# A change to a kernel

A Trainium2 kernel in raw Bass. Each change is traced through the code before it is run; then its result is given, and at the end why.

## The inputs

From the reference program:

~~~python
D_MODEL = 1024
BATCH = 1
SEQ = 512
DEPTH = 2
CHUNK = 64
Q_BLOCK = 128
HEAD_DIM = 64
ROPE_THETA = 10000.0
EPS = 1e-6
A_HEADS = 8
A_LAT = 128
IDX_HEADS = 4
IDX_DIM = 64
TOPK_MAX = 256
B_HEADS = 4
B_VDIM = 2 * HEAD_DIM
C_GROUPS = 8
C_WIDTH = C_GROUPS * HEAD_DIM
SGU_BLOCK = 128
D_WIDTH = 512
CONV_W = 31
D_FF = 2816
PLE_DIM = 256
EVEN_SIZES = (A_HEADS * HEAD_DIM, HEAD_DIM, A_LAT, IDX_HEADS * IDX_DIM, IDX_DIM, IDX_HEADS,
              B_HEADS * 2 * HEAD_DIM, B_HEADS * 2 * HEAD_DIM, B_HEADS * B_VDIM)
EVEN_IN = sum(EVEN_SIZES)
EVEN_OUT = A_HEADS * HEAD_DIM + B_HEADS * B_VDIM
ODD_IN = 2 * C_WIDTH + 2 * D_WIDTH
ODD_OUT = C_WIDTH + D_WIDTH
N_EVEN = (DEPTH + 1) // 2
N_ODD = DEPTH // 2
_first_inputs = first_inputs
_narrow_inputs = first_inputs
EXPAND = 2
D_INNER = EXPAND * D_MODEL
N_MEM = 256
NEG = -1e30
BIG = 1e30
POOL_WINDOWS = (2, 4, 8, 16)
POOL_WIDTH = 3 * D_INNER // 8
POOL_GROUP = POOL_WIDTH // len(POOL_WINDOWS)
RET_HEADS = 4
def setup_inputs(seed=0):
    out = dict(first_inputs(seed))
    for name, value in second_inputs(seed + 1).items():
        if name != "x":
            out[name + "_2"] = value
    return out
def setup_inputs(seed=0):
    import zlib
    import numpy as np
    out = dict(_drawn_inputs(seed))
    spreads = {}
    factors = {'ple_g': 3.066,
     'mem_2': 8.0,
     'norm_g_2': 8.0,
     'mem_norm_g_2': 8.0,
     'rel_bias_2': 200.0,
     'ev_w_in_2': 8.0,
     'ev_pool_w_2': 8.0,
     'ev_pool_scale_2': 8.0,
     'ev_w_mem_kv_2': 8.0,
     'ev_w_out_2': 8.0,
     'od_w_in_2': 8.0,
     'od_cmp_pe_2': 8.0,
     'od_cmp_w1_2': 8.0,
     'od_cmp_b1_2': 168.401,
     'od_cmp_w2_2': 8.0,
     'od_w_mem_kv_2': 8.0,
     'od_w_out_2': 8.0}
    for name, (base, spread) in spreads.items():
        noise = np.random.default_rng([zlib.crc32(name.encode()), seed]).standard_normal(out[name].shape)
        drawn = base * np.exp(spread * noise) if base else spread * noise
        out[name] = __import__('jax').numpy.asarray(drawn.astype(out[name].dtype))
    for name, factor in factors.items():
        out[name] = (out[name] * factor).astype(out[name].dtype)
    return out
~~~

## The kernel

This version passes the check below. Parts that the changes do not touch are left out, as marked.

~~~python
from contextlib import ExitStack
import numpy as np
import concourse.bass as bass
from concourse import mybir
from concourse.alu_op_type import AluOpType as ALU
F32 = mybir.dt.float32
F32R = mybir.dt.float32r
I32 = mybir.dt.int32
ACT = mybir.ActivationFunctionType
P = 128
SEQ = 512
TT = SEQ // P
# ... lines 13 to 24 left out
NSA_H, NSA_G = 12, 2
NCMP = (SEQ - 32) // 16 + 1
BIASW = 512
SMALL = 18448
# ... lines 29 to 62 left out
def decay_tables():
    m, x = np.arange(P)[:, None], np.arange(SEQ)[None, :]
    out = []
    for h in range(RET_H):
        lg = np.log(1.0 - 2.0 ** (-5.0 - h))
        out.append(np.where(x >= m, np.exp(lg * np.maximum(x - m, 0)), 0.0))
# ... lines 69 to 82 left out
_at = 0
for _n, _a in CONSTS.items():
    CONST_AT[_n] = (_at, _a.shape[1])
    _at += _a.shape[1]
CONST_N = _at
def tiles(lo, n, w=P):
    return [(lo + i * w, w) for i in range(n)]
# ... lines 90 to 96 stand in the diff
O2 = dict(q=0, kc=1536, vc=1792, ks=2048, vs=2304, kw=2560, vw=2816, gl=3072, xq=3108, gate=3620)
EV_ROWS = (4, 5, 6, 7, 0, 1, 2, 3)
OD_ROWS = (0, 4, 5, 6, 7, 1, 2, 3)
# ... lines 100 to 112 stand in the diff
                             ("od_out", "od_w_out", 0, "rows", [tiles(0, KT)[i] for i in OD_ROWS])]
                continue
            first = PROJECT_AFTER + 1 if n == "ffn2" else FT
            plan += [(f"{n}_up{l}", (f"{n}_wg", f"{n}_wu"), l, "pair", tiles(0, FT)[:first])]
            if n == "ffn2":
                plan += [(f"ple_p{l}", "ple_wproj", l, "rows", tiles(0, 2)),
                         (f"ffn2_rest{l}", ("ffn2_wg", "ffn2_wu"), l, "pair", tiles(0, FT)[first:])]
            plan += [(f"{n}_down{l}", f"{n}_wd", l, "rows", tiles(0, FT))]
        plan += [(f"ple_g{l}", "ple_wgate", l, "cols", tiles(0, KT))]
    for l, (w, c, kv, wo) in enumerate((("ev_w_in_2", E2, "ev_w_mem_kv_2", "ev_w_out_2"),
                                        ("od_w_in_2", O2, "od_w_mem_kv_2", "od_w_out_2"))):
        plan += [(f"mk{l}", kv, 0, "cols", tiles(0, 4)), (f"mv{l}", kv, 0, "tcols", [[(512, 512)]]),
                 (f"xq{l}", w, 0, "cols", tiles(c["xq"], 4))]
        if l == 0:
            plan += [("za", w, 0, "cols", [tiles(c["za"], 6)[m] for m in ZA_ORDER]),
                     ("rqk", w, 0, "cols", tiles(c["rq"], 8)), ("rv", w, 0, "tcols", [[(c["rv"], 384)], [(c["rv"] + 384, 384)]]),
                     ("gate0", w, 0, "cols", tiles(c["gate"], 16)),
                     ("wo0", wo, 0, "rows", tiles(0, 16))]
        else:
            plan += [("kvc", w, 0, "cols", tiles(c["kc"], 4)),
                     ("nsaqk", w, 0, "cols", tiles(c["q"], 12) + tiles(c["ks"], 2) + tiles(c["kw"], 2)),
# ... lines 134 to 142 left out
        return sum(len(contraction_groups(sum(n for _, n in chunk))) for chunk in t)
# ... lines 144 to 161 left out
        at, _ = STREAM_AT[stage]
# ... lines 163 to 222 left out
        self.handle, self.base = handle, 0
    def at(self, n):
        return self.base + n
    def token(self, n=0):
        return self.handle, self.base + n
    def advance(self, n):
        self.base += n
class Stage:
    def __init__(self, nc):
        self.sync, self.gpsimd = (lambda f: f(nc.sync)), (lambda f: f(nc.gpsimd))
        self.scalar, self.tensor, self.vector = (lambda f: f(nc.scalar)), (lambda f: f(nc.tensor)), (lambda f: f(nc.vector))
    def __enter__(self):
        return self
    def __exit__(self, *_):
        return False
class Core:
    def __init__(self, nc, ctx, dram):
# ... lines 240 to 256 left out
        self.arena = sb("arena", [P, self.arena_n])
        self.ps = ctx.enter_context(nc.psum_tensor("ps", [P, 8, SEQ], F32))
# ... lines 259 to 272 left out
        self.stored = Signal(ctx.enter_context(nc.semaphore("stored")))
# ... lines 274 to 278 left out
        self.bank_read = [None] * 8
    def c(self, name):
        a, n = CONST_AT[name]
        return self.cst[:, a:a + n]
    def v(self, name, j=0, rows=P):
        a, _ = VEC_AT[name]
# ... lines 285 to 294 left out
    def bank(self, pe, b):
        if self.bank_read[b]:
            pe.wait_ge(*self.bank_read[b])
    def vlink(self, ins):
        s = self.s["vec_chain"]
        ins.then_inc(s.handle, 1)
        s.advance(1)
        self.nc.vector.wait_ge(s.handle, s.base)
# ... lines 303 to 316 left out
    def stream(self, sp, end=None):
        for token in self.early_after:
# ... lines 319 to 323 left out
        for dst, src, signal in self.late:
            sp.wait_ge(self.stored.handle, self.stored.at(0))
# ... lines 326 to 372 left out
def start(k, cos, sin):
# ... lines 374 to 379 left out
    small = k.at(SMALL, 16)
# ... lines 381 to 383 left out
    dots, lam_sum, lam_exp = s["lam_dots"], s["lam_sum"], s["lam_exp"]
    def tables(dve):
        dve.wait_ge(*loaded)
        nc.vector.tensor_tensor(small[:, 0:2], lams[:, 0:4:2], lams[:, 1:4:2], ALU.mult).then_inc(dots.handle, 1)
# ... lines 388 to 396 left out
    def copy(act):
        for j in range(2):
            act.wait_ge(product.handle, j + 1)
            nc.scalar.copy(frev[0:NSA_H, j * SEQ:(j + 1) * SEQ], k.ps[0:NSA_H, 6 + j, :]).then_inc(copied.handle, 1)
    def lam_product(pe):
        pe.wait_ge(dots.handle, 1)
        k.bank(pe, 6)
        nc.tensor.matmul(k.ps[:, 6, 0:2], k.c("ones"), small[:, 0:2], start=True, stop=True).then_inc(lam_sum.handle, 1)
        k.bank_read[6] = lam_exp.handle, 1
    def lam_power(act):
        act.wait_ge(lam_sum.handle, 1)
        nc.scalar.activation(small[:, 2:4], k.ps[:, 6, 0:2], ACT.Exp).then_inc(lam_exp.handle, 1)
# ... lines 409 to 412 left out
    def store(sp):
        sp.wait_ge(copied.handle, 2)
        sp.dma_start(k.dram["frev"], frev[0:NSA_H, :]).then_inc(k.stored.handle, 16)
        sp.wait_ge(k.stored.handle, k.stored.at(16))
        for p in range(0, P, P // COPIES):
            k.slabs_upto(sp, k.loaded + 1)
            sp.dma_start(k.dram["frev_copies"][p:p + P // COPIES],
                         bass.AP(k.dram["frev"].tensor, 0, [[0, P // COPIES], [FREV, NSA_H],
                                                            [1, TURN]])).then_inc(k.stored.handle, 16)
    with Stage(nc) as block:
        @block.sync
        def _(sp):
            sp.dma_start(k.vec[:, :], k.dram["vec"]).then_inc(s["vec_loaded"].handle, 16)
            for j in range(4):
                sp.dma_start(k.h[:, 2 * j:2 * j + 2, :], k.dram["x"][:, 2 * j:2 * j + 2, :]).then_inc(k.x_loaded[j], 16)
                if j < 2:
                    k.slabs_upto(sp, j + 1)
            sp.dma_start(k.cst[:, :], k.dram["cst"]).then_inc(s["cst_loaded"].handle, 16)
            k.stream(sp)
        @block.gpsimd
        def _(pool):
            k.low(pool)
        @block.scalar
        def _(act):
            act.wait_ge(s["vec_loaded"].handle, 16)
            for c in range(KT):
                act.wait_ge(k.x_loaded[c // 2], 16)
                feed.round(act, c)
                if c == 1:
                    k.high(act, 1)
                elif c == 3:
                    k.high(act, 2)
            k.all_high(act)
        @block.vector
        def _(dve):
            for c in range(KT):
                feed.rest(dve, c)
# ... lines 450 to 453 left out
        self.handle, self.base = signal.handle, signal.base
# ... lines 455 to 457 left out
    def token(self, n):
        return self.handle, self.base + n
# ... lines 460 to 487 left out
        k.bank_read[bank] = self.rooted.token(1)
# ... lines 489 to 500 left out
class Closing(Sums):
# ... lines 502 to 504 left out
        self.small = k.at(off + (KT + 3) * SEQ, 16)
# ... lines 506 to 517 left out
    def pairs(self, pool):
# ... lines 519 to 545 left out
            k.nc.vector.tensor_scalar(self.sq[:, 0, t * P:(t + 1) * P], k.c("ident"), self.small[:, 4 + t:5 + t], None,
                                      ALU.mult).then_inc(self.spread.handle, 1)
# ... lines 548 to 574 left out
        hi, lo = self.x(c)
# ... lines 576 to 578 left out
    def first_two(self, pe, slabs, done, bank=0, chunk=1):
# ... lines 580 to 601 left out
        self.k, self.src, self.n, self.written, self.bank = k, src, n, written, 0
# ... lines 603 to 649 left out
        self.k.bank_read[self.bank] = self.rooted.token()
# ... lines 651 to 657 left out
class Normalise:
# ... lines 659 to 663 left out
    def round(self, act, c):
        k, n = self.k, self.n
        act.wait_ge(self.raws.handle, self.raws.at(c + 1))
        k.nc.scalar.copy(k.x_hi[:, c, 0:n], self.raw[:, c % 2, 0:n]).then_inc(self.his.handle, 1)
# ... lines 668 to 700 left out
def dense_f(k, stage, widths, evacuate, n=SEQ, norm=None, meanwhile=None, paced=None, rests_by_vector=False):
# ... lines 702 to 708 left out
        def _(sp):
            k.stream(sp)
        @block.gpsimd
        def _(pool):
            if not rests_by_vector:
                k.low(pool)
# ... lines 715 to 742 left out
        def _(act):
            if norm:
                norm.act(act)
            for m, w in enumerate(widths):
                k.high(act, first + m + SPLIT)
                act.wait_ge(done.handle, done.at(m + 1))
                k.high(act, first + m + 1 + SPLIT)
                evacuate(m, k.ps[0:w, m % 8, 0:n]).then_inc(read.handle, 1)
        @block.vector
        def _(dve):
            if norm:
                norm.dve(dve)
            if meanwhile:
                meanwhile(dve, read)
    if norm:
        norm.close()
    tokens = [read.token(m + 1) for m in range(slabs)]
# ... lines 760 to 764 left out
def dense_t(k, stage, widths, evacuate, tts=TT, meanwhile=None, before=None, x=None):
# ... lines 766 to 778 left out
        def _(sp):
            k.stream(sp)
        @block.gpsimd
        def _(pool):
            k.low(pool)
# ... lines 784 to 805 left out
        def _(act):
            if before:
                before(act)
            for j, w in enumerate(widths):
                for t in range(tts):
                    u = j * tts + t
                    k.high(act, begin[j] + len(groups[j]) - 1 + SPLIT)
                    act.wait_ge(done.handle, done.at(u + 1))
                    if t == tts - 1:
                        k.high(act, begin[j] + len(groups[j]) + SPLIT)
                    evacuate(j, t, k.ps[:, u % 8, 0:w]).then_inc(read.handle, 1)
            k.all_high(act)
        if meanwhile:
            block.vector(meanwhile)
    tokens = [read.token(u + 1) for u in range(tts * len(widths))]
    for u, token in enumerate(tokens):
# ... lines 822 to 826 left out
def dense_gated(k, stage, widths, func, finish, scratch, following, aside=None):
    nc, s = k.nc, k.s
    first, slabs = STREAM_AT[stage]
    done, gate, read = s["product_done"], s["act_step"], s["evacuated"]
# ... lines 831 to 834 left out
    rows = following()
    with Stage(nc) as block:
        @block.sync
        def _(sp):
            k.stream(sp, end)
        @block.gpsimd
        def _(pool):
            k.low(pool, end=end)
        @block.tensor
        def _(pe):
            for m in range(n):
                w = widths[m]
                hi, lo = k.slab(pe, first + m, P)
                if m >= 8:
                    pe.wait_ge(gate.handle, gate.at(m - 7))
                else:
                    k.bank(pe, m)
                for c in range(KT):
                    ins = k.product(k.ps[0:w, m % 8, :], (hi[:, c, 0:w], lo[:, c, 0:w]),
                                    (k.x_hi[:, c, :], k.x_lo[:, c, :]), c == 0, c == KT - 1)
                ins.then_inc(done.handle, 1)
                if aside:
                    aside.step("pe", pe, m)
        @block.scalar
        def _(act):
            for m, w in enumerate(widths):
                k.high(act, first + m + SPLIT)
                if m == n - 1:
                    for i in range(2):
                        act.wait_ge(read.handle, read.at(i + 1))
                        rows.round(act, i)
                act.wait_ge(done.handle, done.at(m + 1))
                k.high(act, first + m + 1 + SPLIT)
                if m >= 4:
                    act.wait_ge(read.handle, read.at(m - 3))
                nc.scalar.activation(buf[0:w, m % 4, :], k.ps[0:w, m % 8, :], func).then_inc(gate.handle, 1)
                if aside:
                    aside.step("act", act, m)
        @block.vector
        def _(dve):
            for m, w in enumerate(widths):
                if m == n - 1:
                    for i in range(2):
                        rows.rest(dve, i)
                dve.wait_ge(gate.handle, gate.at(m + 1))
                finish(m, buf[0:w, m % 4, :]).then_inc(read.handle, 1)
                if aside:
                    aside.step("dve", dve, m)
# ... lines 883 to 887 left out
class Rows:
# ... lines 889 to 892 left out
        self.n, self.bank = len(heights), bank
# ... lines 894 to 900 left out
    def round(self, act, i):
        k, w = self.k, self.heights[i]
        k.nc.scalar.copy(k.r_hi[0:w, i % 2, :], self.x[0:w, self.order[i], :]).then_inc(self.his.handle, 1)
# ... lines 904 to 946 left out
    def dve(self, dve, begun=0):
# ... lines 948 to 974 left out
            def _(sp):
                k.stream(sp)
            @block.gpsimd
            def _(pool):
                k.low(pool, self.square)
# ... lines 980 to 982 left out
def rows_add(k, stage, x, heights, scale, bank=0, feed=None, sums=None):
# ... lines 984 to 989 left out
        self.steps = {"pe": pe or {}, "act": act or {}, "dve": dve or {}}
# ... lines 991 to 993 left out
class Projection:
# ... lines 995 to 1001 left out
    def round(self, act):
        k = self.k
        act.wait_ge(*self.loaded)
        for i in range(2):
            k.nc.scalar.copy(k.r_hi[:, i, :], self.src[:, i, :]).then_inc(self.high.handle, 1)
# ... lines 1007 to 1025 left out
    def evacuate(self, act):
        k = self.k
        for m in range(KT):
            act.wait_ge(self.done.handle, self.done.at(m + 1))
            k.nc.scalar.copy(self.out[:, m, :], k.ps[:, 6 + m % 2, :]).then_inc(self.read.handle, 1)
# ... lines 1031 to 1035 left out
def ffn(k, name, layer, feed, rotary=None, projection=None, aside=None, following=None, chunk=1, base=0):
# ... lines 1037 to 1040 left out
    part, done, gate, ready = s["pe_step"], s["product_done"], s["act_step"], s["evacuated"]
# ... lines 1042 to 1050 left out
    with Stage(nc) as block:
        @block.sync
        def _(sp):
            k.stream(sp)
            if aside and aside.sync:
                aside.sync(sp)
        @block.gpsimd
        def _(pool):
            k.low(pool, down.square)
# ... lines 1060 to 1089 left out
        def _(act):
# ... lines 1091 to 1093 left out
            for f in range(FT):
# ... lines 1095 to 1100 left out
                nc.scalar.activation(hidden[:, f, :], hidden[:, f, :], ACT.Silu).then_inc(gate.handle, 1)
# ... lines 1102 to 1115 left out
        def _(dve):
            feed.adds(dve)
            feed.invert(dve)
            for f in range(FT):
# ... lines 1120 to 1128 left out
                dve.wait_ge(gate.handle, gate.at(f + 1))
# ... lines 1130 to 1141 left out
def ple(k, layer, projection, feed, following):
# ... lines 1143 to 1145 left out
    done, scaled, gate, written = s["product_done"], s["up_scaled"], s["act_step"], s["h_written"]
# ... lines 1147 to 1150 left out
    with Stage(nc) as block:
        @block.sync
        def _(sp):
            k.stream(sp)
        @block.gpsimd
        def _(pool):
            k.low(pool)
        @block.tensor
        def _(pe):
            feed.first_two(pe, [lambda j=j: k.slab(pe, first + j, P) for j in range(2)], (done, done), bank=2)
            for m in range(2, n):
                hi, lo = k.slab(pe, first + m, P)
                k.bank(pe, (2 + m) % 8)
                for c in range(KT):
                    ins = k.product(k.ps[:, (2 + m) % 8, :], (hi[:, c, :], lo[:, c, :]), feed.x(c), c == 0, c == KT - 1)
                ins.then_inc(done.handle, 1)
                if m == 2:
                    feed.total(pe, total_bank)
        @block.scalar
        def _(act):
# ... lines 1171 to 1173 left out
            for m in range(n):
# ... lines 1175 to 1180 left out
                nc.scalar.activation(buf[:, m % 4, :], buf[:, m % 4, :], ACT.Sigmoid).then_inc(gate.handle, 1)
# ... lines 1182 to 1191 left out
        def _(dve):
            feed.adds(dve)
            feed.invert(dve)
            for m in range(n):
# ... lines 1196 to 1201 left out
                dve.wait_ge(gate.handle, gate.at(m + 1))
# ... lines 1203 to 1217 left out
class Unit:
    def __init__(self, q, key, bias, v, gate=None, first=True, last=True, dst=None, clamp=False,
                 steps=0):
        self.q, self.key, self.bias, self.v, self.gate = q, key, bias, v, gate
        self.first, self.last, self.dst, self.clamp, self.steps = first, last, dst, clamp, steps
        self.w = key.shape[-1]
def attention(k, units, scratch, background=(), after=(), in_place=True):
# ... lines 1225 to 1234 left out
    summed, stored = s["out_done"], s["out_copied"]
    group = np.cumsum([u.first for u in units]) - 1
    last_of = {int(group[i]): i for i in range(n)}
    with Stage(nc) as block:
        @block.tensor
        def _(pe):
# ... lines 1241 to 1257 left out
                        ins = nc.tensor.transpose(dst, p, k.c("ident"))
# ... lines 1259 to 1261 left out
            def values(i):
# ... lines 1263 to 1265 left out
                if u.first and g >= 2:
                    pe.wait_ge(stored.handle, stored.at(g - 1))
# ... lines 1268 to 1283 left out
        def _(dve):
# ... lines 1285 to 1306 left out
            def store(g):
# ... lines 1308 to 1314 left out
                ins.then_inc(stored.handle, 1)
            steps = iter(background)
            needed = max(u.steps for u in units)
            before = next(i for i in range(n) if units[i].steps == needed)
# ... lines 1319 to 1336 left out
        def _(act):
# ... lines 1338 to 1342 left out
            def copy(i):
                u = units[i]
                rows, m = u.v[0][0], len(u.v)
                act.wait_ge(turned.handle, turned.at(i + 1))
                if i >= 2:
                    act.wait_ge(summed.handle, summed.at(i - 1))
                nc.scalar.copy(pt[0:rows, i % 2, 0:m * P], k.ps[0:rows, 4 + i % 2, 0:m * P]).then_inc(copied.handle, 1)
# ... lines 1350 to 1395 left out
def dense_rope(k, stage, jobs, half, cos, sin, scratch, norm=None):
# ... lines 1397 to 1404 left out
    swapped, added, roped = s["rope_swapped"], s["rope_added"], s["roped"]
# ... lines 1406 to 1409 left out
    with Stage(nc) as block:
        @block.sync
        def _(sp):
            k.stream(sp)
        @block.gpsimd
        def _(pool):
            k.low(pool)
# ... lines 1417 to 1445 left out
        def _(act):
            if norm:
                norm.act(act)
            for m in range(n + 1):
# ... lines 1450 to 1464 left out
                if m - 1 in rank:
                    a = rank[m - 1]
                    act.wait_ge(sums.handle, sums.at(a + 1))
                    if a >= 2:
                        act.wait_ge(roped.handle, roped.at(roped_by[a - 2]))
# ... lines 1470 to 1472 left out
        def _(dve):
            if norm:
                norm.dve(dve)
            def rope(m):
# ... lines 1477 to 1485 left out
                else:
                    ins.then_inc(roped.handle, 1)
                    dve.wait_ge(roped.handle, roped.at(order[m]))
            def normalise(m):
                x, _, scale, rows = jobs[m]
# ... lines 1491 to 1493 left out
                nc.vector.scalar_tensor_tensor(x[0:rows], x[0:rows], scale, inv[0:rows], ALU.mult,
                                               ALU.mult).then_inc(roped.handle, 1)
                dve.wait_ge(roped.handle, roped.at(order[m]))
# ... lines 1497 to 1503 left out
    for m in range(max(0, n - 4), n):
        k.bank_read[m % 4] = added.token(m + 1)
    for a in range(max(0, len(rank) - 2), len(rank)):
        k.bank_read[4 + a % 2] = rooted.token(a + 1)
    for g in (squared, sums, rooted):
        g.advance(len(rank))
    tokens = [roped.token(order[m]) for m in range(n)]
# ... lines 1511 to 1522 stand in the diff
                    lo = 64 * (h % 2)
# ... lines 1524 to 1531 stand in the diff
            for token in after:
                act.wait_ge(*token)
            for i in range(1, TT):
# ... lines 1535 to 1544 stand in the diff
def select_keys(k, dve, dots, cut, iw, scores, top):
    nc = k.nc
    gone = -3e38
    for i in range(1, TT):
        w = P * (i + 1)
        work = scores[:, i, 0:w]
        for h in range(4):
            dve.wait_ge(*cut[i, h])
            wt = iw[:, i, h:h + 1]
            if h == 0:
                k.vlink(nc.vector.tensor_scalar(work, dots[i][h], wt, None, ALU.mult))
            else:
                k.vlink(nc.vector.scalar_tensor_tensor(work, dots[i][h], wt, work, ALU.mult, ALU.add))
            yield i, w
        k.vlink(nc.vector.tensor_tensor(work, work, k.c("chunkmask")[:, SEQ - w:SEQ], ALU.subtract))
        yield i, w
    for i in range(1, TT):
        w = P * (i + 1)
        work = scores[:, i, 0:w]
        for _ in range(TOPK // 8):
            k.vlink(nc.vector.max(top, work))
            k.vlink(nc.vector.match_replace(work, top, work, gone))
            yield i, 2 * w
        k.vlink(nc.vector.tensor_scalar(work, work, gone, BIG, ALU.not_equal, ALU.mult))
        yield i, w
class Pair:
# ... lines 1571 to 1577 stand in the diff
    dg = [k.at(scratch + 3072 + 2 * P * j, 2, P) for j in range(2)]
    low, tot, inv = (k.at(scratch + 3584 + 6 * j, 3, 2) for j in range(3))
    pt = [k.at(at, 2, SEQ) for at in turned_at]
    scored, biased, expd, factor = s["scores_done"], s["biased"], s["exp_done"], s["factor_ready"]
    diag, turned, copied, summed, stored = (s[x] for x in ("diag_done", "turned", "turned_copied", "out_done", "out_copied"))
    weight = np.cumsum([p.i + 1 for p in pairs])
    last = {p.i: j for j, p in enumerate(pairs) if not p.joined}
    needed = {p.i: j for j, p in reversed(list(enumerate(pairs))) if not p.joined}
    joined = 1 + max(j for j, p in enumerate(pairs) if p.joined)
    norm_at = joined + 3
    subln.stored = stored.token(joined)
# ... lines 1589 to 1595 left out
    with Stage(nc) as block:
        @block.tensor
        def _(pe):
# ... lines 1599 to 1620 left out
            def values(p):
                u = pairs[p]
                pe.wait_ge(copied.handle, copied.at(p + 1))
                if p >= 1:
                    pe.wait_ge(stored.handle, stored.at(p))
# ... lines 1626 to 1634 left out
            for it in range(turns):
# ... lines 1636 to 1641 left out
                subln.pe(pe, it - norm_at)
                if it in lift_at:
                    lift.pe(pe, lift_at[it], stored.token(last[lift_at[it]] + 1))
        @block.vector
        def _(dve):
            def bias(p):
                u = pairs[p]
# ... lines 1649 to 1653 left out
                                                   ALU.add, ALU.min, low[:, p % 3, j:j + 1]).then_inc(biased.handle, 1)
            def invert(p):
                dve.wait_ge(expd.handle, expd.at(p + 1))
                ins = nc.vector.reciprocal(inv[:, p % 3, :], tot[:, p % 3, :])
                ins.then_inc(factor.handle, 1)
            def store(p):
# ... lines 1660 to 1667 stand in the diff
                if 3 <= it < n + 3 and pairs[it - 3].joined:
                    store(it - 3)
                if it < n:
# ... lines 1671 to 1680 stand in the diff
        @block.scalar
        def _(act):
            def scale(p):
                act.wait_ge(factor.handle, factor.at(p + 1))
                if p >= 2:
                    act.wait_ge(turned.handle, turned.at(p - 1))
                for j in range(2):
                    ins = nc.scalar.activation(dg[p % 2][:, j, :], gate if pairs[p].joined and j else k.c("ident"), ACT.Copy, scale=inv[:, p % 3, j:j + 1])
                ins.then_inc(diag.handle, 1)
            def exponentials(p):
                u = pairs[p]
# ... lines 1692 to 1697 left out
            def copy(p):
                u = pairs[p]
                act.wait_ge(turned.handle, turned.at(p + 1))
                if p >= 2:
                    act.wait_ge(summed.handle, summed.at(p - 1))
                nc.scalar.copy(pt[p % 2][:, :, 0:u.w], k.ps[:, 4:6, 0:u.w]).then_inc(copied.handle, 1)
            def store(p):
                act.wait_ge(summed.handle, summed.at(p + 1))
                nc.scalar.copy(pairs[p].out,
                               k.ps[:, 6, 0:2 * P].rearrange("p (a b) -> p a b", b=P)).then_inc(stored.handle, 1)
# ... lines 1708 to 1724 left out
        def _(dve):
            for i in range(2):
                rows.rest(dve, i)
    for b in range(4):
        k.bank_read[b] = biased.token(2 * n - 4 + (b if n % 2 == 0 else (b + 2) % 4) + 1)
    for b in range(2):
        k.bank_read[4 + b] = copied.token(n)
    k.bank_read[6] = stored.token(n)
# ... lines 1733 to 1751 left out
        k.bank_read[self.BANK] = self.copied.token(i + 1)
# ... lines 1753 to 1757 left out
class SubNorm:
# ... lines 1759 to 1761 left out
        self.k, self.x, self.work = k, o[:, 4:8], work
        self.small, self.root, self.inv = small, gain[:, 0:16], gain[:, 16:32]
# ... lines 1764 to 1766 left out
        self.stored = None
    def act(self, act, it):
        k, nc = self.k, self.k.nc
        if it == 0:
            act.wait_ge(*self.stored)
# ... lines 1772 to 1786 left out
    def pe(self, pe, it):
# ... lines 1788 to 1797 left out
        if 3 <= it < 7:
# ... lines 1799 to 1801 left out
            nc.tensor.matmul(k.ps[:, self.BANK, :], k.c("ones"), self.work(h), start=True,
                             stop=True).then_inc(self.made.handle, 1)
            k.bank_read[self.BANK] = self.applied.token(h + 1)
    def dve(self, dve, it):
        k, nc = self.k, self.k.nc
        if it == 0:
            k.vlink(nc.vector.tensor_scalar(self.small[:, 6:7], k.v("subln_g"), SHRINK * (1.0 - 0.2), None, ALU.mult))
# ... lines 1809 to 1813 left out
        if 4 <= it < 8:
            h = it - 4
            dve.wait_ge(self.made.handle, self.made.at(h + 1))
            nc.vector.scalar_tensor_tensor(self.x[:, h, :], self.x[:, h, :], self.small[:, 6:7], k.ps[:, self.BANK, :],
                                           ALU.mult, ALU.mult).then_inc(self.applied.handle, 1)
    def applied_to(self, act, h):
        act.wait_ge(self.applied.handle, self.applied.at(h + 1))
def even_mixer(k, cos, sin):
# ... lines 1822 to 1828 stand in the diff
    small = k.at(SMALL, 16)
    scr = 18464
    aq, ak_ik, iq, ik_ak = qk[:, 0:4], qk[:, 4], qk[:, 5:7], qk[:, 7]
    ak, ik = {0: ak_ik[0:64], 64: ik_ak[64:128]}, {0: ik_ak[0:64], 64: ak_ik[64:128]}
    bq, bk = qk[:, 8:12], qk[:, 12:16]
    k.early, k.early_after = [(uv, k.dram["w_uv"])], [k.stored.token()]
    scale = -(64 ** -0.5)
    jobs = ([(aq[:, m, :], "aq_g", scale, P) for m in range(4)] + [(ak_ik, "ak_g", 1.0, 64)]
            + [(iq[:, m, :], None, 1.0, P) for m in range(2)]
            + [(bq[:, m, :], "bq_g", scale, P) for m in range(4)] + [(bk[:, m, :], "bk_g", 1.0, P) for m in range(4)])
    roped = dense_rope(k, "ev_f", jobs, 32, cos, sin, scr, Normalise(k, k.h, "mix_g0"))
    uv_loaded = k.aux.token()
    def other_halves(act):
# ... lines 1842 to 1860 stand in the diff
        q, w = slice(i * P, (i + 1) * P), P * (i + 1)
        half = [slice(0, 64), slice(64, P)]
        return Pair(i, [bq[c, h, q] for c in half], [bk[c, h, 0:w] for c in half], k.c("chunkmask")[:, SEQ - w:SEQ],
                    [bv[:, j, h * P:(h + 1) * P] for j in range(i + 1)], o[:, 4 + h, q], True)
    def sparse(i, j):
        q, w = slice(i * P, (i + 1) * P), P * (i + 1)
        return Pair(i, [aq[lo:lo + 64, j, q] for lo in (0, 64)], [ak[lo][:, 0:w] for lo in (0, 64)], negmask[:, i, 0:w],
                    [vt[:, t, 0:P] for t in range(i + 1)], latents(i)[:, j, :, :], False)
    pairs = [f(i, j) for j in range(4) for f, i in ((differential, 3), (sparse, 0), (differential, 2))]
    pairs += [f(i, j) for j in range(4) for f, i in ((differential, 1), (differential, 0))]
    pairs += [sparse(i, j) for i in (1, 2, 3) for j in range(4)]
    feed = Feed(k, "ffn2_g0")
    dense = qk[:, 8:16, :].rearrange("p a (b c) -> p a b c", c=P)
    subln = SubNorm(k, o, small, k.at(ex_at + 3616, 32), lambda h: dense[:, 2 * h:2 * h + 2, 0:4:3, :])
    lift = Lift(k, uv, latents, o, uv_loaded)
# ... lines 1876 to 1882 stand in the diff
    rows.alone(tile_ready, begun=2)
    return feed
def layer_norm_f(k, groups, dim, scratch, finish=None):
    nc, s = k.nc, k.s
    sq = k.at(scratch, 4, SEQ)
    root = k.at(scratch + 2048, SEQ)
    inv = k.at(scratch + 2560, SEQ)
# ... lines 1890 to 1894 left out
    with Stage(nc) as block:
# ... lines 1896 to 1942 left out
        def _(dve):
            for g in range(n + 1):
                if g < n:
                    dve.wait_ge(summed.handle, summed.at(g + 1))
                    for x, lo, hi in groups[g]:
                        nc.vector.scalar_tensor_tensor(x[lo:hi], k.ps[lo:hi, g % 2, :], -1.0 / dim, x[lo:hi], ALU.mult,
                                                       ALU.add).then_inc(centred.handle, 1)
                if g >= 1:
                    dve.wait_ge(rooted.handle, rooted.at(g))
                    k.vlink(nc.vector.reciprocal(inv, root))
                    for x, lo, hi in groups[g - 1]:
                        ins = nc.vector.tensor_tensor(x[lo:hi], x[lo:hi], inv[lo:hi], ALU.mult)
                        ins.then_inc(used.handle, 1)
                    dve.wait_ge(used.handle, used.at(g * per))
# ... lines 1957 to 1961 left out
def odd_mixer(k):
# ... lines 1963 to 1966 left out
    vt = k.at(8312, TT, 512)
# ... lines 1968 to 1992 left out
    def gate(c):
# ... lines 1994 to 2028 left out
    rows = Rows(k, "od_out", o, [P] * KT,
# ... lines 2030 to 2034 left out
    with Stage(nc) as block:
        @block.gpsimd
        def _(pool):
            pool.wait_ge(*mixing_loaded)
            pool.wait_ge(s["split_done"].handle, k.lows)
            nc.gpsimd.memset(ws[64:128, :, 0:64], 0.0).then_inc(s["pool_step"].handle, 1)
# ... lines 2041 to 2097 left out
        def _(dve):
# ... lines 2099 to 2119 left out
            for t in range(TT):
# ... lines 2121 to 2123 left out
                nc.vector.tensor_tensor(vt[:, t, :], vt[:, t, :], lnb, ALU.add).then_inc(normed.handle, 1)
# ... lines 2125 to 2136 left out
    k.bank_read[conv_bank] = copied.token(1)
    k.bank_read[total_bank] = centred.token(4)
    k.bank_read[square_bank] = lrooted.token(1)
# ... lines 2140 to 2151 left out
    rows.alone(tile_ready, begun=1)
# ... lines 2153 to 2155 left out
class MemoryNorm:
    def __init__(self, k, loaded):
# ... lines 2158 to 2162 left out
        bank = 6
# ... lines 2164 to 2191 left out
        def high(act):
            act.wait_ge(scaled.handle, 1)
            nc.scalar.copy(x_hi, mem).then_inc(rounded.handle, 1)
# ... lines 2195 to 2203 left out
def mem_keys_values(k, layer, ready, norm, sums):
# ... lines 2205 to 2216 left out
    with Stage(nc) as block:
        @block.sync
        def _(sp):
            k.stream(sp)
# ... lines 2221 to 2247 left out
        def _(act):
            for m in range(nk):
                act.wait_ge(done.handle, done.at(m + 1))
                k.high(act, first + m + 1 + SPLIT)
                nc.scalar.copy(mk[:, m, :], k.ps[:, base + m, 0:NMEM]).then_inc(read.handle, 1)
# ... lines 2253 to 2257 left out
            begun = 2 if total_after + 1 < nk else 0
# ... lines 2259 to 2263 left out
            for t in range(2):
# ... lines 2265 to 2267 left out
                nc.scalar.copy(mv[:, t, :], k.ps[:, base + nk + t, :]).then_inc(read.handle, 1)
        @block.gpsimd
        def _(pool):
            assert k.lows == first + SPLIT
            k.lows_upto(pool, first + SPLIT + by_pool)
        @block.vector
        def _(dve):
            sums.invert(dve)
            k.low_by_vector(dve)
            norm.scale(dve, 0)
            for c in range(1, KT):
                norm.scale(dve, c)
                norm.rest(dve, c - 1)
                for _ in range(by_vector.get(c, 0)):
                    k.low_by_vector(dve)
            norm.rest(dve, KT - 1)
        @block.gpsimd
        def _(pool):
            k.low(pool)
# ... lines 2287 to 2343 left out
        def _(pe):
            for token in after:
                pe.wait_ge(*token)
            for m, g, f0, f1, lo, hi, over in POOL_PRODUCTS:
                if lo == 0:
                    k.bank(pe, m)
                for i, (c, k0, k1) in enumerate(over):
                    ins = nc.tensor.matmul(k.ps[lo:hi, m, :], wg[k0:k1, c, f0:f1], za[k0:k1, c, :], start=(i == 0),
                                           stop=(i == 1))
                if hi == P:
                    ins.then_inc(done.handle, 1)
        @block.scalar
        def _(act):
            for m in range(6):
                act.wait_ge(done.handle, done.at(m + 1))
                nc.scalar.activation(out[:, m, :], k.ps[:, m, :], ACT.Copy,
                                     scale=k.v("pool_scale", m)).then_inc(copied.handle, 1)
    for m in range(6):
        k.bank_read[m] = copied.token(m + 1)
# ... lines 2363 to 2379 left out
        for m, (x, lo, hi) in enumerate(self.x[h]):
# ... lines 2381 to 2385 left out
        for m, (_, lo, hi) in enumerate(self.x[h]):
# ... lines 2387 to 2389 left out
        k.bank_read[7] = self.rooted.token(h + 1)
# ... lines 2391 to 2408 left out
def retention(k, q, key, v, out, decay, scr, centred, centre_last):
# ... lines 2410 to 2415 left out
    with Stage(nc) as block:
# ... lines 2417 to 2447 left out
        def _(dve):
            for u in range(n):
                h, j = u // TT, u % TT
                dve.wait_ge(scored.handle, scored.at(u + 1))
                if u >= 2:
                    dve.wait_ge(summed.handle, summed.at(u - 1))
                nc.vector.tensor_tensor(att[:, u % 2, 0:SEQ - j * P], k.ps[:, u % 2, 0:SEQ - j * P],
                                        decay[:, h, 0:SEQ - j * P], ALU.mult).then_inc(decayed.handle, 1)
                if 1 <= u <= TT:
                    centre_last(dve, u - 1)
                if u >= 7 and j == 3:
                    norm.invert(dve, h - 1, 0)
                if u >= 8 and j == 0:
                    norm.invert(dve, h - 2, 1)
        @block.scalar
        def _(act):
            def copy(h):
                act.wait_ge(summed.handle, summed.at((h + 1) * TT))
                for m, (c, lo, hi, _) in enumerate(RET_PARTS[h]):
                    nc.scalar.copy(out[lo:hi, c, :], k.ps[lo:hi, 2 + 2 * (h % 2) + m, :]).then_inc(copies.handle, 1)
            copy(0)
            for h in range(1, RET_H):
                norm.square(act, h - 1)
                norm.take_root(act, h - 1)
                copy(h)
    for b in range(2):
        k.bank_read[b] = decayed.token(n - 1 + b)
# ... lines 2475 to 2487 left out
def gate_and_project(k, layer, y, heights, scratch, sums=None, aside=None):
    nc = k.nc
    rows = dense_gated(k, f"gate{layer}", heights, ACT.Silu,
                       lambda m, gate: nc.vector.tensor_tensor(y[0:heights[m], m, :], y[0:heights[m], m, :], gate,
                                                               ALU.mult),
                       scratch, following=lambda: rows_add(k, f"wo{layer}", y, heights, 1.0, sums=sums), aside=aside)
    rows.alone(begun=2)
ODD_BASE = 16 * SEQ
def second_even(k, mem_ready, sums):
# ... lines 2497 to 2512 left out
    dense_f(k, "za", [P] * 6, lambda m, ps: nc.scalar.copy(za[:, ZA_ORDER[m], :], ps),
            meanwhile=pool_windows(k, za, recip, k.at(14336, 2, SEQ), loaded))
    windowed = s["vec_chain"].token()
    k.early, k.early_after = [(decay, k.dram["decay"])], [windowed]
    roped = dense_rope(k, "rqk", [(qk[:, m, :], None, P ** -0.5 if m < 4 else 1.0, P) for m in range(8)], 64,
# ... lines 2518 to 2541 left out
    dense_t(k, "rv", [384] * 2, evac, before=lambda act: act.wait_ge(*roped[-1]), meanwhile=centre_first)
# ... lines 2543 to 2549 left out
def compress_and_project(k, kc, vc, kcmp, vcmp, scr, w1, evacuate, after, second_loaded):
# ... lines 2551 to 2558 left out
    steps = 16
    assert n == steps
    k.slabs_end(done, [done.at(u + 1) for u in range(n)])
    with Stage(nc) as block:
        @block.sync
        def _(sp):
            for u in range(n - 2):
                k.slabs_upto(sp, first + u + SPLIT + RING)
                sp.wait_ge(part.handle, part.at(u + 1))
                sp.dma_start(w1[u % 2], k.dram["cmp_w1"][u + 2]).then_inc(k.cmp_loaded[u % 2].handle, 16)
            k.stream(sp)
        @block.gpsimd
        def _(pool):
            k.low(pool)
        @block.vector
        def _(dve):
            dve.wait_ge(*after)
            for u in range(n):
                src = kc if u < 8 else vc
                if u >= 2:
                    dve.wait_ge(part.handle, part.at(u - 1))
                for li in range(4):
                    l = 4 * (u % 8) + li
                    dst = x[:, u % 2, li * m2:(li + 1) * m2].rearrange("p (g j) -> p g j", g=2)
                    ins = nc.vector.tensor_scalar(dst, src[:, :, l:l + 16 * (NCMP - 1) + 1:16],
                                                  k.v("cmp_pe", 32 * (u // 8) + l), None, ALU.add)
                ins.then_inc(ready.handle, 1)
# ... lines 2586 to 2630 left out
        def _(act):
# ... lines 2632 to 2644 left out
            nc.scalar.copy(kcmp[:, 0:m2], k.ps[:, 0, 0:m2]).then_inc(copied.handle, 1)
            for g in range(2):
                act.wait_ge(second.handle, second.at(2 + g))
                nc.scalar.copy(vcmp[0:NCMP, g, :], k.ps[0:NCMP, 1 + g, 0:P]).then_inc(copied.handle, 1)
    for b in range(3):
        k.bank_read[b] = copied.token(b + 1)
    k.bank_read[3] = hidden.token(4)
# ... lines 2652 to 2656 left out
def second_odd(k, mem_ready, sums):
# ... lines 2658 to 2687 left out
        def _(dve):
            dve.wait_ge(*values[-1])
            dve.wait_ge(s["bias_loaded"].handle, 16)
            k.vlink(nc.vector.tensor_scalar(gl[:, 0, 0:NSA_H], gl[:, 0, 0:NSA_H], k.c("seen"), None, ALU.mult))
    units = []
    for i in reversed(range(TT)):
        q = slice(i * P, (i + 1) * P)
        w = P * (i + 1)
        for h in range(NSA_H):
# ... lines 2697 to 2702 left out
            for b in range(2):
                units.append(Unit(qh, keys[:, 2 * b + g, 0:w], bias[:, h, SEQ - w:SEQ],
                                  [(P, vals[:, j, b * 256 + g * P:b * 256 + (g + 1) * P]) for j in range(i + 1)],
                                  gate=gl[:, i, NSA_H * (b + 1) + h:NSA_H * (b + 1) + h + 1], first=False,
                                  last=(b == 1), dst=qh))
    attention(k, units, scr, after=values[-1:])
# ... lines 2709 to 2711 left out
def finish(k, closing):
# ... lines 2713 to 2715 left out
    with Stage(nc) as block:
        @block.vector
        def _(dve):
            closing.invert(dve)
            dve.wait_ge(closing.inverted.handle, closing.inverted.at(1))
            for c in range(KT):
                nc.vector.scalar_tensor_tensor(out[:, c, :], k.h[:, c, :], k.v("final_g", c), k.ps[:, 7, :], ALU.mult,
                                               ALU.mult).then_inc(ready.handle, 1)
# ... lines 2724 to 2726 left out
        def _(pe):
            closing.totals(pe)
            closing.over_partitions(pe)
        @block.sync
        def _(sp):
            for c in range(0, KT, 2):
                sp.wait_ge(ready.handle, ready.at(c + 2))
                sp.dma_start(k.dram["out"][:, c:c + 2, :], out[:, c:c + 2, :]).then_inc(k.stored.handle, 16)
            sp.wait_ge(k.stored.handle, k.stored.at(16 * KT // 2))
# ... lines 2736 to 2800 left out
~~~

## The check

Each version is built for the chip and then run in the instruction-level simulator with its race detector on. The run must end, and the outputs must be finite and agree with the reference within bounds. A version can fail by a data race, a semaphore race, a deadlock, NaN or inf, wrong values, a read of memory that it has not written, or a refusal by the build. The simulator fills memory that was never written with NaN and refuses most reads of bytes that still belong to an earlier tile.

## Change 1, to the kernel above

~~~diff
--- before.py
+++ after.py
@@ -90,7 +90,7 @@
 EV = dict(aq=0, ak=512, av=576, iq=704, ik=960, iw=1024, bq=1028, bk=1540, bv=2052)
 EV_F = [[t] for t in tiles(EV["aq"], 4)] + [[(EV["ak"], 64), (EV["ik"], 64)]] + [
     [t] for t in tiles(EV["iq"], 2) + tiles(EV["bq"], 4) + tiles(EV["bk"], 4)]
-EV_T = [[(EV["av"], P), (EV["bv"], 194)], [(EV["bv"] + 194, 318), (EV["iw"], 4)]]
+EV_T = [[(EV["iw"], 4), (EV["av"], P), (EV["bv"], 190)], [(EV["bv"] + 190, 322)]]
 OD_F = [t for c in range(4) for t in (tiles(1024, 4)[c], tiles(1536, 4)[c])] + tiles(0, 4)
 OD_T = [[(512, 512)]]
 E2 = dict(za=0, rq=768, rk=1280, rv=1792, xq=2560, gate=3072)
@@ -100,13 +100,15 @@
 ZA_ORDER = (5, 4, 3, 2, 1, 0)
 RESTS, REST_EVERY = 16, 6
 PROJECT_AFTER = 16
+SELECT_FIRST = 10
 def stream_plan():
     plan = []
     for l in range(2):
         for n in ("ffn1", "mix", "ffn2"):
             if n == "mix":
                 if l == 0:
-                    plan += [("ev_f", "ev_w_in", 0, "cols", EV_F), ("ev_t", "ev_w_in", 0, "tcols", EV_T),
+                    plan += [("ev_f", "ev_w_in", 0, "cols", EV_F), ("ev_t0", "ev_w_in", 0, "tcols", EV_T[:1]),
+                             ("ev_t1", "ev_w_in", 0, "tcols", EV_T[1:]),
                              ("ev_out", "ev_w_out", 0, "rows", [tiles(0, KT)[i] for i in EV_ROWS])]
                 else:
                     plan += [("od_f", "od_w_in", 0, "cols", OD_F), ("od_t", "od_w_in", 0, "tcols", OD_T),
@@ -1511,12 +1513,13 @@
     for g in (done, swapped, added, roped):
         g.advance(n)
     return tokens
-def index_dots(k, iq, ik, dots, after):
+def index_dots(k, iq, ik, dots, halves, after, bank):
     nc, s = k.nc, k.s
     done, cut = s["product_done"], s["act_step"]
     with Stage(nc) as block:
         @block.tensor
         def _(pe):
+            pe.wait_ge(*halves)
             for i in range(1, TT):
                 for h in range(4):
                     u = (i - 1) * 4 + h
@@ -1524,8 +1527,8 @@
                     if u >= 4:
                         pe.wait_ge(cut.handle, cut.at(u - 3))
                     else:
-                        k.bank(pe, u)
-                    nc.tensor.matmul(k.ps[:, u % 4, 0:P * (i + 1)], iq[lo:lo + 64, h // 2, i * P:(i + 1) * P],
+                        k.bank(pe, bank + u)
+                    nc.tensor.matmul(k.ps[:, bank + u % 4, 0:P * (i + 1)], iq[lo:lo + 64, h // 2, i * P:(i + 1) * P],
                                      ik[lo][:, 0:P * (i + 1)], start=True, stop=True).then_inc(done.handle, 1)
         @block.scalar
         def _(act):
@@ -1535,10 +1538,10 @@
                 for h in range(4):
                     u = (i - 1) * 4 + h
                     act.wait_ge(done.handle, done.at(u + 1))
-                    nc.scalar.activation(dots[i][h], k.ps[:, u % 4, 0:P * (i + 1)], ACT.Relu).then_inc(cut.handle, 1)
+                    nc.scalar.activation(dots[i][h], k.ps[:, bank + u % 4, 0:P * (i + 1)], ACT.Relu).then_inc(cut.handle, 1)
     tokens = {(i, h): cut.token((i - 1) * 4 + h + 1) for i in range(1, TT) for h in range(4)}
     for b in range(4):
-        k.bank_read[b] = tokens[TT - 1, b]
+        k.bank_read[bank + b] = tokens[TT - 1, b]
     for g in (done, cut):
         g.advance(4 * (TT - 1))
     return tokens
@@ -1571,7 +1574,7 @@
     def __init__(self, i, q, key, bias, v, out, joined):
         self.i, self.q, self.key, self.bias, self.v, self.out, self.joined = i, q, key, bias, v, out, joined
         self.w = P * (i + 1)
-def paired_attention(k, pairs, scratch, turned_at, gate, steps, lift, subln, rows):
+def paired_attention(k, pairs, scratch, turned_at, gate, work, begun, lift, subln, rows):
     nc, s = k.nc, k.s
     n = len(pairs)
     ex = [k.at(scratch + 1024 * j, 2, SEQ) for j in range(3)]
@@ -1660,8 +1663,7 @@
                 dve.wait_ge(summed.handle, summed.at(p + 1))
                 nc.vector.tensor_scalar(pairs[p].out, k.ps[:, 6, 0:P], -BIG, BIG, ALU.max,
                                         ALU.min).then_inc(stored.handle, 1)
-            work = steps(dve)
-            spent = 0
+            spent = begun
             due = [weight[p] / weight[needed[TT - 1] - 1] for p in range(n)]
             upto = np.cumsum([5 * P * (2 + 3 + 4)] + [(2 * (TOPK // 8) + 1) * P * (i + 1) for i in range(1, TT)])
             for it in range(turns):
@@ -1671,10 +1673,10 @@
                     if not pairs[it].joined and pairs[it].i > 0:
                         assert spent >= upto[pairs[it].i]
                     bias(it)
-                    if spent < min(1.0, due[it]) * upto[-1]:
+                    if spent < begun + min(1.0, due[it]) * (upto[-1] - begun):
                         spent += next(work)[1]
                     invert(it)
-                    while spent < min(1.0, due[it]) * upto[-1]:
+                    while spent < begun + min(1.0, due[it]) * (upto[-1] - begun):
                         spent += next(work)[1]
                 subln.dve(dve, it - norm_at)
             assert next(work, None) is None
@@ -1822,7 +1824,7 @@
     nc, s = k.nc, k.s
     qk = k.at(0, 16, SEQ)
     tv = k.at(8192, TT, 644)
-    vt, bv, iw = tv[:, :, 0:P], tv[:, :, P:640], tv[:, :, 640:644]
+    iw, vt, bv = tv[:, :, 0:4], tv[:, :, 4:4 + P], tv[:, :, 4 + P:644]
     o = k.at(10768, KT, SEQ)
     negmask = k.at(15888, TT, SEQ)
     uv = k.at(17936, 512)
@@ -1842,19 +1844,20 @@
         act.wait_ge(*roped[4])
         nc.scalar.copy(ik_ak[0:64], ak_ik[64:128])
         nc.scalar.copy(ik_ak[64:128], ak_ik[0:64])
-    dense_t(k, "ev_t", [322, 322], lambda j, t, ps: nc.scalar.copy(tv[:, t, j * 322:(j + 1) * 322], ps),
-            before=other_halves)
+    begun = dense_t(k, "ev_t0", [322], lambda j, t, ps: nc.scalar.copy(tv[:, t, 0:322], ps), before=other_halves)
     ex_at, turned_at = scr, (14864, 2560)
     dots = {1: [k.inv[:, 0:2 * P], k.inv[:, 2 * P:4 * P], negmask[:, 0, P:3 * P], negmask[:, 1, 2 * P:4 * P]],
             2: [k.at(ex_at + 3648 + h * 3 * P, 3 * P) for h in range(4)],
             3: [k.at(10768 + h * 4 * P, 4 * P) for h in range(4)]}
     weighted = negmask[:, 2, 3 * P:4 * P]
-    cut = index_dots(k, iq, ik, dots, (roped[-1], k.stored.token()))
-    with Stage(nc) as block:
-        @block.vector
-        def _(dve):
-            k.vlink(nc.vector.tensor_copy(negmask[:, 0, 0:P], k.c("chunkmask")[:, SEQ - P:SEQ]))
-            k.vlink(nc.vector.tensor_scalar(weighted, k.c("ident"), small[:, 5:6], None, ALU.mult))
+    cut = index_dots(k, iq, ik, dots, begun[0], (roped[-1], k.stored.token()), 4)
+    work = select_keys(k, nc.vector, dots, cut, iw, negmask, small[:, 8:16])
+    spent = []
+    def select_first(dve):
+        k.vlink(nc.vector.tensor_copy(negmask[:, 0, 0:P], k.c("chunkmask")[:, SEQ - P:SEQ]))
+        k.vlink(nc.vector.tensor_scalar(weighted, k.c("ident"), small[:, 5:6], None, ALU.mult))
+        spent.append(sum(next(work)[1] for _ in range(5 * (TT - 1) + SELECT_FIRST)))
+    dense_t(k, "ev_t1", [322], lambda j, t, ps: nc.scalar.copy(tv[:, t, 322:644], ps), meanwhile=select_first)
     def latents(i):
         return qk[:, 8:16, (3 - i) * P:(4 - i) * P].rearrange("p (a b) c -> p b a c", a=2)
     def differential(i, h):
@@ -1876,7 +1879,7 @@
     rows = Rows(k, "ev_out", o, [P] * KT,
                 lambda m, ps: nc.vector.tensor_tensor(k.h[:, m, :], ps, k.h[:, m, :], ALU.add), order=EV_ROWS, feed=feed)
     paired_attention(k, pairs, ex_at, turned_at, weighted,
-                     lambda dve: select_keys(k, dve, dots, cut, iw, negmask, small[:, 8:16]), lift, subln, rows)
+                     work, spent[0], lift, subln, rows)
     def tile_ready(act, i):
         if EV_ROWS[i] >= 4:
             subln.applied_to(act, EV_ROWS[i] - 4)
~~~

### Trace

1. The hunks in order.
 - `EV_T`: `iw` moves to the front; pieces are 4+128+190 and 322 columns.
 - `SELECT_FIRST = 10`; stage `ev_t` becomes `ev_t0` and `ev_t1`.
 - `index_dots`: gains `halves` and `bank`; PSUM banks move from 0..3 to 4..7.
 - `paired_attention`: takes a running generator `work` and a count `begun`; the pacing formula changes.
 - `even_mixer`: `tv` views shift; `dense_t` runs twice with `index_dots` between; the mask setup and 25 selection steps move into `ev_t1`'s vector part.

2. Widths and views. The first chunk is 4+128+190 = 322 and the second is 322, so both match the widths `[322]`. The `bv` columns split as 190 + 322 = 512. In `tv`, `iw` is 0:4, `vt` 4:132 and `bv` 132:644. The first copy fills 0:322, which is iw, av and 190 columns of bv; the second fills 322:644. Each view therefore holds the columns its name says. Three pieces in one chunk is new, where two were used before. The loader is left out, but the plan helper sums over a list, `sum(n for _, n in chunk)`, which fits any number of pieces.

3. Stage names. `ev_t` is looked up through `STREAM_AT[stage]`, and both new names stand in the plan in the order they are used, between `ev_f` and `ev_out`. The slab helpers are left out, so only this order can be checked. A one-chunk `dense_t` already has a counterpart in `od_t`, whose `OD_T` holds one chunk.

4. Can `index_dots` read `ik_ak` before it is written? ScalarE runs `other_halves` through `before`, and only then the evacuations that increment `read`. `tokens = [read.token(u + 1) ...]` makes `begun[0]` the first evacuation. ScalarE is strict FIFO by the Trainium skill's page on PSUM, so that increment follows both half copies. `pe.wait_ge(*halves)` stands before the first matmul and supplies the order that the bank waits used to give.

5. Can `iq` be read before rope finishes? PE runs `ev_t0` first, and its four units use banks 0..3. Those banks carry `added.token(12..15)` from the 15 rope jobs (m = 11..14 map to banks 3, 0, 1, 2). The `iq` jobs are 5 and 6, so the added counts PE has met belong to later jobs. The old `ev_t` began with these same four bank entries; the split removes none of them before `index_dots`. The bodies that increment `added` are left out.

6. PSUM banks. `ev_t0` uses 0..3 (u = 0..3). `index_dots` u = 0..3 uses 4..7, each behind `k.bank(pe, bank + u)`; u = 4 returns to bank 4 behind `cut.at(1)`, and u = 11 uses bank 7 behind `cut.at(8)`. ScalarE reads `bank + u % 4`, the same bank. Afterwards `bank_read[4..7]` is `tokens[3, 0..3]`, cuts 9 to 12, the last readers. `ev_t1` uses 0..3 again, whose entries are `ev_t0`'s reads, set by the loop over `tokens`. Matmul width at i = 3 is 512 fp32, one bank. No bank has two open owners.

7. Does DVE read `iw` or `dots` too early? `select_keys` opens each step that reads `dots` or `iw` with `dve.wait_ge(*cut[i, h])`. Cut 1 is a ScalarE instruction after all four `ev_t0` evacuations, so `iw` for t = 0..3 has landed. Every `dots[i][h]` is written by the activation its own token counts. `iw` had to move into the first chunk for this, and it did.

8. Buffers shared while `ev_t1` runs. Its matmuls read `x_hi`/`x_lo` and slabs; its copies write `tv[..., 322:644]`, arena 8192..10768. The dots live in `k.inv`, `negmask` (15888 on), 10768..12816 and 22112..23648. None meets `tv`. Within `negmask`, work for i = 1 is row 1 columns 0:256 while `dots[1][3]` is row 1 columns 256:512; `weighted` is row 2 from 384 and work for i = 2 stops at 384; `dots[1][2]` is row 0 from 128, past the row-0 mask. The first matmul of a later `turned` copy into 2560..3584 (the old `iq`) comes after all dots.

9. Does `bv` reach its reader? The second part is copied by ScalarE in `ev_t1`, ahead of every ScalarE instruction of `paired_attention`. PE's `values` waits `copied.at(p + 1)`, a later ScalarE increment. FIFO closes that.

10. Deadlock between the three stages? PE order is `ev_t0`, dots, `ev_t1`; ScalarE has the same order; of the other engines' work DVE waits only for cuts. ScalarE's `k.stored.token()` was already waited for by SP through `early_after`. `k.all_high(act)` at the end of `ev_t0` may need `ev_t1` slabs loaded. Its body and the ring's release lines are left out, so how far it runs is unseen; the printed calls show no wait back on the dots.

11. Generator and pacing. `block.vector(meanwhile)` runs the function at once, so `spent[0]` exists before `paired_attention`. In units of P, 15 combining steps cost 45 and 10 steps of 2·2 cost 40, giving `begun` = 85. `upto` is 45, 111, 210, 342. The 32 pairs have cumulative weight 44 before index 20, 52 before 24 and 64 before 28; due is taken against 64. Before pair 20, spent is at least 85 + 0.6875·257, about 262, above 111. Before 24 it is at least about 294, above 210. Before 28 due is 1.0 and all 342 are spent. The asserts hold, and the next call to the generator returns None.

12. Semaphores and chain. The 25 early steps go through `vlink`, whose base advances at each call, so resuming the generator later continues the count. `product_done` and `act_step` are advanced by 12 before `ev_t1`; in `ev_t1` only the cut waits of the vector part are on `act_step`. The removed stage held only DVE self-links, so no cross-engine wait went with it; `weighted` reaches ScalarE behind `factor`.

13. Weighing. No fault follows from the printed lines. The riskiest access is PE's read of `ik` now that its banks no longer carry the evacuation tokens; `pe.wait_ge(*halves)` closes it. What remains is the unseen slab loader and rounding code with three pieces and split stages. The forecast is a pass.

Verdict before the run: it passes the check (chance of passing: 83 in 100).

### Result

The version passed the check. It also gave the right result on a Trainium2 chip.

## Why change 1 passed

A near version failed with a data race:

~~~text
RaceCondition: Single-core race (core 0)
READ(arena) without proper synchronization with prior op WRITE(arena) which is Activation instruction #254, but this READ is only synchronized with Activation instructions through #253.
Prior Instruction I-3777 : ACT TensorCopy wait:S[roped]>=6 out=[dt.float32@arena_set+3584:[[23689, 64], [1, 512]]] in=[dt.float32@arena_set+1518144:[[23689, 64], [1, 512]]] 
[cut]
~~~

From that version to this one:

~~~diff
--- before.py
+++ after.py
@@ -1514,5 +1514,5 @@
         g.advance(n)
     return tokens
-def index_dots(k, iq, ik, dots, after, bank):
+def index_dots(k, iq, ik, dots, halves, after, bank):
     nc, s = k.nc, k.s
     done, cut = s["product_done"], s["act_step"]
@@ -1520,4 +1520,5 @@
         @block.tensor
         def _(pe):
+            pe.wait_ge(*halves)
             for i in range(1, TT):
                 for h in range(4):
@@ -1844,5 +1845,5 @@
         nc.scalar.copy(ik_ak[0:64], ak_ik[64:128])
         nc.scalar.copy(ik_ak[64:128], ak_ik[0:64])
-    dense_t(k, "ev_t0", [322], lambda j, t, ps: nc.scalar.copy(tv[:, t, 0:322], ps), before=other_halves)
+    begun = dense_t(k, "ev_t0", [322], lambda j, t, ps: nc.scalar.copy(tv[:, t, 0:322], ps), before=other_halves)
     ex_at, turned_at = scr, (14864, 2560)
     dots = {1: [k.inv[:, 0:2 * P], k.inv[:, 2 * P:4 * P], negmask[:, 0, P:3 * P], negmask[:, 1, 2 * P:4 * P]],
@@ -1850,5 +1851,5 @@
             3: [k.at(10768 + h * 4 * P, 4 * P) for h in range(4)]}
     weighted = negmask[:, 2, 3 * P:4 * P]
-    cut = index_dots(k, iq, ik, dots, (roped[-1], k.stored.token()), 4)
+    cut = index_dots(k, iq, ik, dots, begun[0], (roped[-1], k.stored.token()), 4)
     work = select_keys(k, nc.vector, dots, cut, iw, negmask, small[:, 8:16])
     spent = []
~~~

The weakest point was the PE read of the swapped index keys in `index_dots`. The ScalarE copies of `other_halves` write them, and the new banks 4 to 7 carry no token from those copies. Before the change `ev_t` ran eight units over banks 0 to 7, so `k.bank(pe, u)` made the dots wait for evacuations that follow the copies. `ev_t0` uses only banks 0 to 3. The line that restores the order is `pe.wait_ge(*halves)`, with `halves` being `begun[0]`, the token of the first `ev_t0` evacuation, issued on ScalarE after both copies.

The near version lacks that wait. Its message names I-3777, a ScalarE copy to arena +3584. That is 7 x 512, so `ik_ak`, partitions 0 to 63; the source, 1518144 = 64 x 23689 + 2048, is `ak_ik[64:128]`. It is the first copy, #254; the reader was ordered only through #253. The reader's text is cut; it is likely the dots matmul on `ik[0]`.

The deciding rule, that a cross-engine read must be synchronized with the writer's engine through the writing instruction or a later one, comes from the message's count and from the Trainium skill: engines synchronise only through semaphores, and ScalarE's queue is FIFO.

The trace in hindsight. The forecast was right. Step 4 decided it: it asks whether `ik_ak` can be read early and closes on `pe.wait_ge(*halves)`, noting that the wait replaces the order the old bank entries gave. The recount agrees: 15 rope jobs, banks 4 to 7 with cuts 9 to 12, 85 units begun, 111, 210 and 342 needed, about 262 and 294 reached; the needed and reached counts take `TOPK` as 128, and the line that sets `TOPK` is left out. Steps 2, 3, 5, 8, 10 and 11 rest partly on left-out lines: the slab loader, the increments of `added`, the body of `dense_t`, `all_high`, and the value of `TOPK`. The pass settles for the check the three-piece chunk, the split stages and the deadlock doubt; the chip run gave the right result too. The near version on a chip: not run.

To carry over. When a stage is split or its PSUM banks move, list which SBUF writes the old bank waits also ordered, and check that an explicit wait on the writing engine now covers each of those reads.
